# A change to a kernel

A Trainium2 kernel in Tile. Each change is traced through the code before it is run; then its result is given, and at the end why.

## The inputs

From the reference program:

~~~python
D_MODEL = 1024
BATCH = 1
SEQ = 1024
DEPTH = 1
N_MIXERS = 2
N_HYENA_LAYERS = (DEPTH + N_MIXERS - 1) // N_MIXERS
N_NA_LAYERS = DEPTH // N_MIXERS
GRID_W = 64
RMS_EPS = 1e-6
HY_SHORT_CONV = 3
HY_EMB_DIM = 33
HY_N_BANDS = (HY_EMB_DIM - 1) // 2
HY_FILTER_WIDTH = 64
HY_FAST_DECAY_PCT = 0.3
HY_SLOW_DECAY_PCT = 1.5
HY_DECAY_TARGET = 1e-2
NA_HEADS = 16
NA_HEAD_DIM = D_MODEL // NA_HEADS
NA_KH = 8
NA_KW = 16
FFN_HIDDEN = -(-8 * D_MODEL // (3 * 256)) * 256
kernel_name = "hybrid_hyena_natten_encoder"
_drawn_inputs = setup_inputs
def setup_inputs(seed: int = 0) -> dict:
    key = jax.random.key(seed)
    ks = iter(jax.random.split(key, 40))
    nrm = lambda shape, scale: scale * jax.random.normal(next(ks), shape, jnp.float32)
    D, F, NH, NN = D_MODEL, FFN_HIDDEN, N_HYENA_LAYERS, N_NA_LAYERS
    base_decay = jnp.abs(jnp.linspace(math.log(HY_DECAY_TARGET) / HY_SLOW_DECAY_PCT,
                                      math.log(HY_DECAY_TARGET) / HY_FAST_DECAY_PCT, D, dtype=jnp.float32))
    return {
        "x": nrm((BATCH, SEQ, D), 1.0),
        "norm_mix": 1.0 + nrm((DEPTH, D), 0.02),
        "norm_ffn": 1.0 + nrm((DEPTH, D), 0.02),
        "norm_final": 1.0 + nrm((D,), 0.02),
        "hy_w_in": nrm((NH, D, 3 * D), D ** -0.5),
        "hy_b_in": nrm((NH, 3 * D), 0.02),
        "hy_conv_w": nrm((NH, HY_SHORT_CONV, 3 * D), HY_SHORT_CONV ** -0.5),
        "hy_conv_b": nrm((NH, 3 * D), 0.02),
        "hy_f_w1": nrm((NH, HY_EMB_DIM, HY_FILTER_WIDTH), HY_EMB_DIM ** -0.5),
        "hy_f_b1": nrm((NH, HY_FILTER_WIDTH), 0.02),
        "hy_f_w2": nrm((NH, HY_FILTER_WIDTH, HY_FILTER_WIDTH), HY_FILTER_WIDTH ** -0.5),
        "hy_f_b2": nrm((NH, HY_FILTER_WIDTH), 0.02),
        "hy_f_w3": nrm((NH, HY_FILTER_WIDTH, HY_FILTER_WIDTH), HY_FILTER_WIDTH ** -0.5),
        "hy_f_b3": nrm((NH, HY_FILTER_WIDTH), 0.02),
        "hy_f_freq": 1.0 + nrm((NH, HY_FILTER_WIDTH), 0.02),
        "hy_f_wout": nrm((NH, HY_FILTER_WIDTH, 2 * D), HY_FILTER_WIDTH ** -0.5),
        "hy_decay": base_decay * (1.0 + nrm((NH, 2, D), 0.05)),
        "hy_skip": nrm((NH, D), 0.5),
        "hy_w_out": nrm((NH, D, D), D ** -0.5),
        "hy_b_out": nrm((NH, D), 0.02),
        "na_w_qkv": nrm((NN, D, 3 * D), D ** -0.5),
        "na_b_qkv": nrm((NN, 3 * D), 0.02),
        "na_rpb": nrm((NN, NA_HEADS, 2 * NA_KH - 1, 2 * NA_KW - 1), 0.02),
        "na_w_o": nrm((NN, D, D), D ** -0.5),
        "na_b_o": nrm((NN, D), 0.02),
        "ffn_w_gate": nrm((DEPTH, D, F), D ** -0.5),
        "ffn_w_up": nrm((DEPTH, D, F), D ** -0.5),
        "ffn_w_down": nrm((DEPTH, F, D), F ** -0.5),
    }
def setup_inputs(seed=0):
    import zlib
    import numpy as np
    out = dict(_drawn_inputs(seed))
    spreads = {}
    factors = {'norm_mix': 3.148,
     'norm_ffn': 12.898,
     'norm_final': 8.961,
     'hy_b_in': 3.52,
     'hy_conv_b': 3.364,
     'hy_f_b1': 8.0,
     'hy_f_b2': 8.0,
     'hy_f_b3': 8.0,
     'hy_f_freq': 8.0,
     'hy_decay': 3.354,
     'hy_b_out': 22.552}
    for name, (base, spread) in spreads.items():
        noise = np.random.default_rng([zlib.crc32(name.encode()), seed]).standard_normal(out[name].shape)
        drawn = base * np.exp(spread * noise) if base else spread * noise
        out[name] = __import__('jax').numpy.asarray(drawn.astype(out[name].dtype))
    for name, factor in factors.items():
        out[name] = (out[name] * factor).astype(out[name].dtype)
    return out
~~~

## The kernel

This version passes the check below. Parts that the changes do not touch are left out, as marked.

~~~python
from contextlib import ExitStack
import numpy as np
import concourse.bass as bass
import concourse.tile as tile
from concourse import mybir
from concourse.masks import make_identity
from concourse._compat import with_exitstack
F32 = mybir.dt.float32
F32R = mybir.dt.float32r
AF = mybir.ActivationFunctionType
ALU = mybir.AluOpType
AX = mybir.AxisListType
D = 1024
L = 1024
F = 2816
P = 128
NB = 8
TCKW = dict(schedule_with_timeline_sim=True)
POS = (0, 1, 3, 6, 4, 5, 7, 2)
KAPPA = float(np.sqrt(0.5))
EPS = 1e-6
MAGIC = 12582912.0
INV2PI = float(np.float32(1.0 / (2.0 * np.pi)))
PI_IN = float(np.nextafter(np.float32(np.pi), np.float32(0)))
# ... lines 25 to 55 left out
def packed(inputs, const):
    def diag2(w):
        n, c = w.shape
        o = np.zeros((2 * n, 2 * c), np.float32)
        o[:n, :c] = w
        o[n:, c:] = w
        return o
    def columns(v, n):
        return np.asarray(v).reshape(n, P).T
# ... lines 65 to 70 left out
    vec = [np.tile(np.asarray(inputs[k]).reshape(64), 2)[:, None] for k in
# ... lines 72 to 89 left out
def hyena_ffn_kernel(ctx: ExitStack, tc: tile.TileContext, a: dict, out: bass.AP):
    nc = tc.nc
    V, S, G, T = nc.vector, nc.scalar, nc.gpsimd, nc.tensor
    xv = a["x"][0].rearrange("(m j) d -> m j d", j=NB)
    ov = out[0].rearrange("(m j) d -> m j d", j=NB)
    TERMS = ((0, 0), (0, 1), (1, 0))
    sb = ctx.enter_context(tc.tile_pool(name="sb", bufs=1))
    ps = ctx.enter_context(tc.tile_pool(name="ps", bufs=2, space=bass.MemoryType.PSUM))
    def mm_psum(name):
        return ps.tile([P, 1024], F32, tag="mm", name=name)
    def cv_psum(name):
        return ps.tile([P, 1024], F32, tag="cv", name=name)
    def slot(tag, name, shape=(1024,), dt=F32):
        return sb.tile([P, *shape], dt, tag=tag, name=name)
    def small(name, *shape, tag=None, bufs=1, dt=F32):
        return sb.tile([P, *shape], dt, tag=tag or name, name=name, bufs=bufs)
    def load(dst, src):
        return nc.sync.dma_start(dst, src).ins
    def split(hi, lo, src, eng=None):
        S.copy(hi, src)
        (eng or V).tensor_tensor(lo, src, hi.bitcast(F32), ALU.subtract)
    u2 = [
        [slot(f"u{part}{th}", f"u{part}{th}", (NB, 512), F32R) for th in range(2)]
        for part in "hl"
    ]
    def gemm(pt, w, k, first, last, halves=(0, 1)):
        for ti, (wi, ui) in enumerate(TERMS):
            for h in halves:
                T.matmul(
                    pt[:, h * 512 : (h + 1) * 512],
                    w[wi],
                    u2[ui][h][:, k, :],
                    start=first and ti == 0,
                    stop=last and ti == len(TERMS) - 1,
                )
    def low_dma(hi, lo, src):
        S.activation(lo, hi.bitcast(F32), AF.Copy, scale=-1.0)
        G.dma_start(lo.bitcast(F32), src, accum_op=ALU.add)
    def split_dma(hi, lo, src):
        S.copy(hi, src)
        low_dma(hi, lo, src)
    def split_y(i, src, eng=None):
        for th in range(2):
            split(u2[0][th][:, i, :], u2[1][th][:, i, :], src[:, th * 512 : (th + 1) * 512], eng)
# ... lines 134 to 142 left out
    def rstd_of(ss, n, nm):
        w = small(nm, 32, tag=f"rs{n}", bufs=2)
        rt, r0, q = (w[:, i * n : (i + 1) * n] for i in range(3))
        S.activation(rt, ss, AF.Sqrt, bias=epst)
        return ss, rt, r0, q
    def rstd_rest(ss, rt, r0, q):
        V.reciprocal(r0, rt)
        V.scalar_tensor_tensor(q, ss, EPS, r0, ALU.add, ALU.mult)
        V.scalar_tensor_tensor(q, q, -0.5, r0, ALU.mult, ALU.mult)
        V.scalar_tensor_tensor(r0, q, 1.5, r0, ALU.add, ALU.mult)
        return r0
    w_raw, w_hl = {}, {}
    w_count = [0]
    def w_load(n, tag="wt"):
        wt = slot(tag, f"wt{n}", (NB, P))
        load(wt, a["hy_w_in"][0][:, n * P : (n + 1) * P].rearrange("(k p) c -> p k c", p=P))
        w_raw[n] = wt
    def w_high(n, tag=None):
        whl = slot(tag or f"whl{w_count[0] % 2}", f"whl{n}", (2, NB, P), F32R)
        w_count[0] += 1
        S.copy(whl[:, 0], w_raw[n])
        w_hl[n] = whl[:, 0], whl[:, 1]
    def w_low(n):
        low_dma(*w_hl[n], w_raw.pop(n))
    def w_split(n):
        w_high(n)
        w_low(n)
    z_psum = {}
    def project(n, ks, halves=(0, 1)):
        if n not in z_psum:
            z_psum[n] = mm_psum(f"z{n}")
        for k in ks:
            gemm(z_psum[n], [x[:, k, :] for x in w_hl[n]], k, k == 0, k == NB - 1, halves)
# ... lines 176 to 220 left out
    def idle_products(n):
        for _ in range(n):
            T.transpose(idle[:, 0:P], ident, ident)
    def spread_weight():
        for h in range(2):
            c = slice(h * 512, (h + 1) * 512)
            pt = cv_psum(f"gain{h}")
            T.matmul(pt[:, 0:512], rows[0:1, 1, 0:P], rows[0:1, 0, c], start=True, stop=True)
            V.tensor_scalar(gmix[:, c], pt[:, 0:512], 1.0, None, ALU.mult)
    xns, tps = {}, {}
    def square(j):
        S.activation(
            slot("sT", f"jk{j}"), xs[j], AF.Square, scale=1.0 / 32.0, accum_out=sums[:, j : j + 1]
        )
    rs = {}
    roots = {}
    def root(j, n=1):
        roots[j] = rstd_of(sums[:, j : j + n], n, f"ra{j}")
    def rstd(j, n=1):
        r = rstd_rest(*roots.pop(j))
        for q in range(n):
            rs[j + q] = r[:, q : q + 1]
    def scaled(j):
        xn = xns[j] = slot(("s0", "s1", "xz", "vz")[j % 4], f"xn{j}")
        V.scalar_tensor_tensor(xn, xs[j], rs[j], gmix, ALU.mult, ALU.mult)
    def turn_in(j):
        pt = (mm_psum if j in (0, 2) else cv_psum)(f"tp{j}")
        for k in range(NB):
            T.transpose(pt[:, k * P : (k + 1) * P], xns[j][:, k * P : (k + 1) * P], ident)
        tps[j] = pt.rearrange("p (k m) -> p k m", k=NB)
    def u_of(part, j):
        return u2[part][j // 4][:, :, j % 4 * P : (j % 4 + 1) * P]
    def u_high(j):
        S.copy(u_of(0, j), tps[j])
    def u_low(j):
        V.tensor_tensor(u_of(1, j), tps[j], u_of(0, j).bitcast(F32), ALU.subtract)
    def conv_params():
        bi, cw = cols[:, 0:24], [cols[:, 24 + 24 * i : 48 + 24 * i] for i in range(3)]
        V.tensor_tensor(beta, cw[0], cw[1], ALU.add)
        V.tensor_tensor(beta, beta, cw[2], ALU.add)
        V.tensor_tensor(beta, beta, bi, ALU.mult)
        V.tensor_tensor(beta, beta, cols[:, 96:120], ALU.add)
        V.scalar_tensor_tensor(edge[:, :, 0], cw[0], -1.0, bi, ALU.mult, ALU.mult)
        V.scalar_tensor_tensor(edge[:, :, 1], cw[2], -1.0, bi, ALU.mult, ALU.mult)
    mlp_psum = {}
    def half(t, li):
        return t[:, li // 2, li % 2 * 512 : (li % 2 + 1) * 512]
    def mlp_mm(li):
        pm = mlp_psum[li] = cv_psum(f"pmlp{li}")
        T.matmul(
            pm[:, 0:512],
            (w1, w2, w3)[li],
            feat if li == 0 else half(hnn, li - 1),
            start=True,
            stop=True,
        )
    def mlp_turns(li):
        ar = half(ark, li)
        V.tensor_scalar(ar, mlp_psum[li][:, 0:512], cols2[:, li + 1 : li + 2], turn, ALU.add, ALU.mult)
    def mlp_wrap(li):
        ar, kq = half(ark, li), half(ark, 3)
        V.tensor_scalar(kq, ar, MAGIC, None, ALU.add)
        V.scalar_tensor_tensor(ar, kq, MAGIC, ar, ALU.subtract, ALU.subtract)
    def mlp_sin(li):
        S.activation(half(hnn, li), half(ark, li), AF.Sin, scale=-2.0 * PI_IN)
    def both_mm():
        pm = mlp_psum[3] = cv_psum("pboth")
        for h in range(2):
            T.matmul(pm[:, h * 512 : (h + 1) * 512], both[:, h], half(hnn, 2), start=True, stop=True)
    def hs_parts():
        for h in range(2):
            c = slice(h * 512, (h + 1) * 512)
            pm = mlp_psum[3][:, c]
            S.copy(hs[:, c], pm)
            V.tensor_tensor(hs[64:128, c], pm[64:128], hs[64:128, c].bitcast(F32), ALU.subtract)
# ... lines 296 to 308 left out
    yd = ctx.enter_context(tc.tile_pool(name="yd", bufs=1, space=bass.MemoryType.DRAM))
    xb = yd.tile([P, NB, 1024], F32, tag="xb", name="xb")
    ydram = [yd.tile([P, 1024], F32, tag=f"yd{i}", name=f"yd{i}") for i in range(NB - 2)]
    def weights_of(n):
        return (cols[:, 24 + 24 * i + n : 25 + 24 * i + n] for i in range(3))
    def conv_base(z, n):
        _, w1_, _ = weights_of(n)
        S.activation(z, z_psum[n], AF.Identity, bias=beta[:, n : n + 1], scale=w1_)
    def conv_rest(z, n):
        w0, _, w2_ = weights_of(n)
# ... lines 319 to 329 left out
    def tap_buf():
        if not tap_bufs:
            two = slot("gg0", "taps", (2, 1024))
            tap_bufs.extend([two[:, 0], two[:, 1], slot("ct_g", "tap2")])
        n_tap[0] += 1
        return tap_bufs[(n_tap[0] - 1) % 3]
    second = {}
    def conv_dma(z, n, between=None):
        w0, _, w2_ = weights_of(n)
        pt = z_psum.pop(n)
        ta, tb = tap_buf(), tap_buf()
        S.activation(ta[:, 128:1024], pt[:, 0:896], AF.Copy, scale=w0)
        S.activation(ta[:, 1:128], pt[:, 896:1023], AF.Copy, scale=w0)
        S.copy(ta[:, 0:1], edge[:, n, 0:1])
        G.dma_start(z, ta, accum_op=ALU.add)
        if between:
            between()
        S.activation(tb[:, 0:896], pt[:, 128:1024], AF.Copy, scale=w2_)
        S.activation(tb[:, 896:1023], pt[:, 1:128], AF.Copy, scale=w2_)
        S.copy(tb[:, 1023:1024], edge[:, n, 1:2])
        second[n] = z, tb
    def second_tap(n):
        z, tb = second.pop(n)
        G.dma_start(z, tb, accum_op=ALU.add)
    def ab_tiles(tag, nm):
        ab = slot(tag, nm + "ab", (2, 2, 4, P))
        return ab[:, 0], ab[:, 1]
    def butterfly(av, bv, o, nm, packed=False):
# ... lines 358 to 361 left out
        of = o.rearrange("p r q c -> p (r q) c")
# ... lines 363 to 365 left out
        cc = ct[:, 0:4].rearrange("p (r q) c -> p r q c", r=2)
        uu, vv = ct[:, 4:6], ct[:, 6:8]
        d0, d1 = (3, 2) if packed else (2, 3)
        d1s = av[:, ::-1, d1]
        b2s = bv[:, ::-1, b2]
        steps = [
            (cc, av[:, :, 0:2], a23, ALU.add),
            (a23, av[:, :, 0:2], a23, ALU.subtract),
            (uu, bv[:, :, 1], bv[:, :, b3], om),
            (vv, bv[:, :, 1], bv[:, :, b3], op_),
            (o[:, :, 0], cc[:, :, 0], cc[:, :, 1], ALU.add),
# ... lines 377 to 380 left out
            (af[:, 1:5:3], bv[:, :, 0], b2s, ALU.subtract),
            (bf[:, 0:6:5], uu, vv[:, ::-1], ALU.add),
            (bf[:, 1:5:3], uu, vv[:, ::-1], ALU.subtract),
        ]
        for n, (dst, x, y, op) in enumerate(steps):
# ... lines 386 to 391 left out
    def run(steps, n=None):
        for x in steps:
            if x == n:
                return
    def first_level(pt, av, bv, r):
        ar, br = (t[:, r].rearrange("p j c -> p (j c)") for t in (av, bv))
        S.copy(br, pt[:, 512:1024])
        V.tensor_tensor(ar, pt[:, 0:512], br, ALU.add)
        V.tensor_tensor(br, pt[:, 0:512], br, ALU.subtract)
    F_ = {}
    fwq = slot("fwq", "fwq", (2, 2, 2, P), F32R)
    class Filter:
        def __init__(f, i):
            f.i = i
            c = slice(i * P, (i + 1) * P)
            f.fw = small(f"fw{i}", 2, P, tag="fw")
            f.dc = small(f"dc{i}", 2, P, tag="dc", bufs=2)
            src = a["hy_f_wout"][0].rearrange("k (h d) -> k h d", h=2)[:, :, c]
            load(f.fw[0:64], src)
            load(f.fw[64:128], src)
            load(f.dc, a["hy_decay"][0][:, c].partition_broadcast(P))
            F_[i] = f
        def ready(f):
            i = f.i
            f.fwh, f.fwl = fwq[:, i % 2, 0], fwq[:, i % 2, 1]
            S.copy(f.fwh, f.fw)
            S.activation(f.dc, f.dc, AF.Abs)
            f.hw = slot("hw", f"hw{i}", (NB, 2, P))
        def window(f, j):
            S.activation(f.hw[:, j], f.dc, AF.Exp, scale=negt[:, j : j + 1])
        def low(f):
            V.tensor_tensor(f.fwl, f.fw, f.fwh.bitcast(F32), ALU.subtract)
        def windows(f):
            f.ready()
            f.low()
            for j in range(NB):
                f.window(j)
# ... lines 429 to 439 left out
        def taps(f):
            for hf in range(2):
                hv = f.hw[:, 4 * hf : 4 * hf + 4].rearrange("p j h c -> p (j h c)")
                V.tensor_tensor(hv, f.ph[hf], hv, ALU.mult)
            V.memset(f.hw[0:1, 0, 1, :], 0.0)
# ... lines 445 to 454 left out
        def first(f, r):
            if r == 0:
                f.av, f.bv = ab_tiles("ab_g", f"g{f.i}")
            first_level(f.pg[r], f.av, f.bv, r)
        def butterfly(f):
            f.gg = slot("gg1", f"gg{f.i}", (2, NB, P))
            return butterfly(f.av, f.bv, f.gg, f"g{f.i}")
        def absolute(f):
            f.hv = f.hw.rearrange("p j h c -> p (j h c)")
            S.activation(f.hv, f.hv, AF.Abs)
        def norm(f):
            f.l1 = l1s[:, f.i % 2]
            for n in (1024, 512, 256):
                V.tensor_tensor(f.hv[:, 0:n], f.hv[:, 0:n], f.hv[:, n : 2 * n], ALU.add)
            V.tensor_tensor(f.l1, f.hv[:, 0:128], f.hv[:, 128:256], ALU.add)
# ... lines 470 to 473 left out
    def x1_base(b):
        z = blocks[b]
        z.xz = slot("xz", f"xz{b}")
        conv_base(z.xz, 8 + b)
    def x1_rest(b):
        conv_rest(blocks[b].xz, 8 + b)
    def v_conv(b, between=None):
        z = blocks[b]
        z.vz = slot("vz", f"vz{b}")
        conv_base(z.vz, 16 + b)
        conv_dma(z.vz, 16 + b, between)
    def x0_conv(b, last=False):
        z = blocks[b]
        z.x0 = slot("vz" if last else "x0", f"x0{b}")
        conv_base(z.x0, b)
        if last:
            conv_rest(z.x0, b)
        else:
            conv_dma(z.x0, b)
    def signal(b):
        z = blocks[b]
        z.s = slot(f"s{b % 2}", f"sig{b}")
        V.tensor_tensor(z.s, z.vz, z.xz, ALU.mult)
    def turn_signal(b):
        z = blocks[b]
        z.pst = cv_psum(f"pst{b}")
        for j in range(NB):
            T.transpose(z.pst[:, j * P : (j + 1) * P], z.s[:, j * P : (j + 1) * P], ident)
    def turned_signal(b):
        z = blocks[b]
        z.sT = slot("sT", f"sT{b}", (NB, P))
        S.copy(z.sT.rearrange("p j c -> p (j c)"), z.pst)
    def forward_mm(b):
        z = blocks[b]
        z.pp = []
        for r in range(2):
            pt = cv_psum(f"pp{b}_{r}")
            for j in range(NB):
                T.matmul(
                    pt[:, j * P : (j + 1) * P], fwd[r][:, j, :], z.sT[:, j, :], start=True, stop=True
                )
            z.pp.append(pt)
    def forward_first(b, r):
        z = blocks[b]
        if r == 0:
            z.av, z.bv = ab_tiles("ab_d", f"s{b}")
        first_level(z.pp[r], z.av, z.bv, r)
    def forward_rest(b):
        z = blocks[b]
        z.ss = slot("ss", f"ss{b}", (2, NB, P))
        return butterfly(z.av, z.bv, z.ss, f"s{b}")
    def pointwise(b):
        z, gg = blocks[b], F_[b].gg
        z.cr = slot("cr", f"cr{b}", (2, NB, P))
        V.tensor_tensor(z.cr, z.ss[:, 0:1].broadcast_to([P, 2, NB, P]), gg[:, ::-1], ALU.mult)
        V.tensor_tensor(z.ss[:, 0], z.ss[:, 1], gg[:, 0], ALU.mult)
        V.scalar_tensor_tensor(z.ss[:, 1], z.ss[:, 1], -1.0, gg[:, 1], ALU.mult, ALU.mult)
        V.tensor_tensor(z.cr, z.cr, z.ss, ALU.add)
    def inverse(b):
        z = blocks[b]
        av, bv = ab_tiles("ab_d", f"y{b}")
        V.tensor_tensor(av, z.cr[:, :, 0:4], z.cr[:, :, 4:8], ALU.add)
        V.tensor_tensor(bv, z.cr[:, :, 0:4], z.cr[:, :, 4:8], ALU.subtract)
        z.vv = slot("cr", f"vv{b}", (2, NB, P))
        run(butterfly(av, bv, z.vv, f"y{b}", packed=True))
    def inverse_mm(b):
        z = blocks[b]
        z.pn = cv_psum(f"pn{b}")
        T.matmul(z.pn[:, 0:1], F_[b].l1, ones, start=True, stop=True)
        z.py = cv_psum(f"py{b}")
        for j in range(NB):
            o = z.py[:, j * P : (j + 1) * P]
            T.matmul(o, z.vv[:, 1, POS[j], :], inv[:, 0, j, :], start=True, stop=False)
            T.matmul(o, z.vv[:, 0, POS[j], :], inv[:, 1, j, :], start=False, stop=True)
    def skip_scale(b):
        s = blocks[b].s
        S.activation(s, s, AF.Copy, scale=cols2[:, 4 + b : 5 + b])
    def scale_of(b):
        z = blocks[b]
        z.rn = small(f"rn{b}", 1, tag="rn", bufs=2)
        V.reciprocal(z.rn, z.pn[:, 0:1])
    def finish(b):
        z = blocks[b]
        if not hasattr(z, "rn"):
            scale_of(b)
        V.scalar_tensor_tensor(z.s, z.py, z.rn, z.s, ALU.mult, ALU.add)
    def gate(b):
        z = blocks[b]
        V.tensor_tensor(z.s, z.s, z.x0, ALU.mult)
        if b < NB - 2:
            load(ydram[b], z.s)
        else:
            split_y(b, z.s)
    def x_plus_bias(j):
        load(xb[:, j], xv[:, j, :])
    def add_bias(j):
        G.dma_start(xb[:, j], a["hy_b_out"].partition_broadcast(P)[:, 0, :], accum_op=ALU.add)
    def first_half(n, ti):
        piece(n, 0, 512, ti)
# ... lines 573 to 681 left out
    conv_params()
    F_[0].low()
    hs_parts()
    z0 = blocks[0]
# ... lines 686 to 691 left out
    F_[0].window(4)
    F_[0].window(5)
    F_[0].window(6)
    F_[0].window(7)
    conv_rest(z0.vz, 16)
    second_half(8, 1)
    second_half(8, 2)
    first_half(8, 2)
    def period(b):
        nxt = b + 1 < NB
        f = F_[b]
        f.taps_mm()
        x1_base(b)
        f.taps()
        early, late = (17 + b, b) if nxt else (b, None)
        project(early, (0, 1))
        if b > 0:
            second_tap(b - 1)
        x1_rest(b)
        signal(b)
        f.spectrum_mm()
        f.first(0)
        if nxt:
            w_split(b)
            w_load(9 + b)
        turn_signal(b)
        f.first(1)
        turned_signal(b)
        project(early, (2,))
        f.absolute()
        steps = f.butterfly()
        run(steps, 4)
        forward_mm(b)
        forward_first(b, 0)
        forward_first(b, 1)
        project(early, range(3, NB))
        run(steps)
        f.norm()
        if b > 0:
            skip_scale(b - 1)
            inverse_mm(b - 1)
        if nxt:
            w_split(9 + b)
            if 1 <= b <= 4:
                x_plus_bias(2 * b - 2)
                x_plus_bias(2 * b - 1)
            Filter(b + 1)
            v_conv(b + 1)
            project(b, range(NB))
        run(forward_rest(b))
        if b > 0:
            finish(b - 1)
        if nxt:
            n2 = 18 + b if b + 2 < NB else b + 1
            w_load(n2)
            F_[b + 1].windows()
            second_tap(17 + b)
        pointwise(b)
        if b > 0:
            gate(b - 1)
        inverse(b)
        if nxt:
            w_split(n2)
            if 1 <= b <= 4:
                add_bias(2 * b - 2)
                add_bias(2 * b - 1)
            if b + 2 < NB:
                w_load(b + 1)
            x0_conv(b)
            project(9 + b, range(NB))
    for b in range(NB - 1):
        period(b)
    wo = a["hy_w_out"][0].rearrange("(k p) d -> p k d", p=P)
    wo_slots = (("whl0", "gg0", "fwd01", "ab_g"), ("hw", "gg1", "ss", "ab_d"))
    wos = [[None] * 4, [None] * 4]
    wo_raw = {}
    def wo_load(h, q, tag):
        raw = wo_raw[h, q] = slot(tag, f"wo{h}{q}", (2, 512))
        load(raw, wo[:, 2 * q : 2 * q + 2, h * 512 : (h + 1) * 512])
    def wo_split(h, q):
        hl = slot(wo_slots[h][q], f"wohl{h}{q}", (2, 2, 512), F32R)
        split_dma(hl[:, 0], hl[:, 1], wo_raw.pop((h, q)))
        wos[h][q] = hl[:, 0], hl[:, 1]
    yrs = {}
    def y_load(k, t):
        yrs[k] = t
        load(t, ydram[k])
    def y_high(k):
        for th in range(2):
            S.copy(u2[0][th][:, k, :], yrs[k][:, th * 512 : (th + 1) * 512])
    def y_low(k):
        for th in range(2):
            low_dma(u2[0][th][:, k, :], u2[1][th][:, k, :], yrs[k][:, th * 512 : (th + 1) * 512])
    def out_mm(o, h, j, k, terms=range(len(TERMS))):
        th, m = divmod(j, 4)
        for ti in terms:
            yi, wi = TERMS[ti]
            T.matmul(
                o,
                u2[yi][th][:, k, m * P : (m + 1) * P],
                wos[h][k // 2][wi][:, k % 2, :],
                start=(k == 0 and ti == 0),
                stop=(k == NB - 1 and ti == len(TERMS) - 1),
            )
    PAIRS = [(j, j + 4) for j in range(4)]
    po = []
    def out_part(m, ks, terms=range(len(TERMS))):
        for k in ks:
            for q, j in enumerate(PAIRS[m]):
                out_mm(po[m][:, q * 512 : (q + 1) * 512], 0, j, k, terms)
    x1_tags = ("x0", "s0", "xz", "sT", "ct_g", "ct_d", "s1", "vz")
    x1 = {}
    def x1_load(j):
        x1[j] = slot(x1_tags[j], f"x1{j}")
        load(x1[j], xb[:, j])
    b, f = NB - 1, F_[NB - 1]
    f.taps_mm()
    x1_base(b)
    f.taps()
    project(b, (0, 1))
    second_tap(b - 1)
    wo_load(0, 0, "wt")
    wo_split(0, 0)
    y_load(0, slot("hs", "yr0"))
    x1_rest(b)
    signal(b)
    wo_load(0, 1, "xz")
    wo_load(0, 2, "wt")
    y_load(1, slot("ct_g", "yr1"))
    f.spectrum_mm()
    f.first(0)
    turn_signal(b)
    f.first(1)
    turned_signal(b)
    project(b, (2,))
    steps = f.butterfly()
    run(steps, 4)
    wo_split(0, 1)
    forward_mm(b)
    forward_first(b, 0)
    forward_first(b, 1)
    project(b, range(3, NB))
    run(steps)
    y_load(2, slot("fwd2", "yr2"))
    y_load(3, slot("sT", "yr3"))
    wo_split(0, 2)
    f.absolute()
    skip_scale(b - 1)
    f.norm()
    inverse_mm(b - 1)
    scale_of(b - 1)
    x0_conv(b, True)
    wo_load(0, 3, "xz")
    yr45 = slot("whl1", "yr45", (2, 1024))
    y_load(4, yr45[:, 0])
    y_load(5, yr45[:, 1])
    wo_load(1, 0, "wt")
    po += [mm_psum("po00"), mm_psum("po01"), cv_psum("po02")]
    for k in range(6):
        y_high(k)
        y_low(k)
        for m in range(3):
            out_part(m, (k,), (0, 1))
    wo_split(0, 3)
    run(forward_rest(b))
    pointwise(b)
    for k in range(6):
        for m in range(3):
            out_part(m, (k,), (2,))
    finish(b - 1)
    gate(b - 1)
    wo_split(1, 0)
    x1_load(4)
    gffn = slot("fwd2", "gffn")
    load(gffn, a["norm_ffn"].partition_broadcast(P)[:, 0, :])
    x1_load(2)
    x1_load(3)
    wo_load(1, 1, "whl1")
    x1_load(0)
    x1_load(1)
    inverse(b)
    skip_scale(b)
    wo_load(1, 2, "wt")
    wo_load(1, 3, "hs")
    wo_split(1, 1)
    x1_load(5)
    out_part(0, (6,), (0, 2))
    out_part(1, (6,), (0, 2))
    out_part(0, (6,), (1,))
    inverse_mm(b)
    out_part(1, (6,), (1,))
    out_part(2, (6,))
    finish(b)
    gate(b)
    wo_split(1, 2)
    x1_load(7)
    x1_load(6)
    po.append(cv_psum("po03"))
    out_part(3, range(7))
    wo_split(1, 3)
    S.sqrt(warm, ones)
    NF = F // P
    NP = NF // 2
    HD = [yd.tile([P, NP, 512], F32, tag=f"hd{i}", name=f"hd{i}") for i in range(7)]
    X1D = [yd.tile([P, 1024], F32, tag=f"xd{j}", name=f"xd{j}") for j in range(NB)]
    wg, wu, wd = a["ffn_w_gate"][0], a["ffn_w_up"][0], a["ffn_w_down"][0]
    def store(dst, src):
        G.dma_start(dst, src)
    sq2a = small("sq2", NB, 2)
    sq2 = [sq2a[:, j] for j in range(NB)]
    def x1_half(j, h, o):
        c = slice(h * 512, (h + 1) * 512)
        V.tensor_tensor(x1[j][:, c], x1[j][:, c], o, ALU.add)
        S.activation(
            slot("junk", f"jq{j}{h}", (512,)),
            x1[j][:, c],
            AF.Square,
            scale=1.0 / 32.0,
            accum_out=sq2[j][:, h : h + 1],
        )
        load(X1D[j][:, c], x1[j][:, c])
    for m in range(4):
        out_part(m, (NB - 1,))
        for q, j in enumerate(PAIRS[m]):
            x1_half(j, 0, po[m][:, q * 512 : (q + 1) * 512])
    hyena.close()
    tops, rqs = {}, {}
    def t_op(nm, hi_tag, lo_tags):
        hi = slot(hi_tag, f"{nm}h", (4, 512), F32R)
        if len(lo_tags) == 1:
            lo = [slot(lo_tags[0], f"{nm}l", (4, 512), F32R)]
        else:
            lo = [slot(t, f"{nm}l{i}", (2, 512), F32R) for i, t in enumerate(lo_tags)]
        tops[nm] = (hi, lo)
    def norm_begin(j):
        w = rqs[j] = small(f"rq{j}", 32, tag="rs1", bufs=2)
        V.scalar_tensor_tensor(w[:, 0:1], sq2[j][:, 1:2], EPS, sq2[j][:, 0:1], ALU.add, ALU.add)
        S.sqrt(w[:, 1:2], w[:, 0:1])
    def norm_end(j):
        sc, rt, r0, q = (rqs[j][:, i : i + 1] for i in range(4))
        V.reciprocal(r0, rt)
        V.scalar_tensor_tensor(q, sc, -0.5, r0, ALU.mult, ALU.mult)
        V.tensor_tensor(q, q, r0, ALU.mult)
        V.scalar_tensor_tensor(r0, q, 1.5, r0, ALU.add, ALU.mult)
        for h in range(2):
            d = x1[j][:, h * 512 : (h + 1) * 512]
            V.scalar_tensor_tensor(d, d, r0, gffn[:, h * 512 : (h + 1) * 512], ALU.mult, ALU.mult)
    def normed(j):
        norm_begin(j)
        norm_end(j)
    def turned(j):
        pt = cv_psum(f"tp{j}")
        for k in range(NB):
            T.transpose(pt[:, k * P : (k + 1) * P], x1[j][:, k * P : (k + 1) * P], ident)
        return pt.rearrange("p (k m) -> p k m", k=NB)
    def cols_of(m):
        return slice(m * P, (m + 1) * P)
    def top_left(m, pt):
        ms = cols_of(m)
        S.copy(u2[0][0][:, :, ms], pt)
        S.copy(x1[m].rearrange("p (k m) -> p k m", k=NB), pt)
        return lambda: V.tensor_tensor(
            u2[1][0][:, :, ms], pt, u2[0][0][:, :, ms].bitcast(F32), ALU.subtract
        )
    class Right:
        def __init__(t, m, pt):
            t.m, t.ms, t.pt = m, cols_of(m), pt
            if m < 3:
                tt = slot("inv", f"tt{m}", (4, 4, P))
                t.t3, t.t2, t.t1, t.t4 = (tt[:, i] for i in range(4))
            else:
                ta, tb = slot("s1", "tta", (2, 4, P)), slot("xz", "ttb", (2, 4, P))
                t.t3, t.t2, t.t1, t.t4 = ta[:, 0], ta[:, 1], tb[:, 0], tb[:, 1]
            t.left = x1[m].rearrange("p (i k m) -> p i k m", i=2, k=4)
            t.b12, t.b22 = pt[:, 0:4], pt[:, 4:8]
        def sums12(t):
            S.copy(t.t3, t.b12)
            V.tensor_tensor(t.t1, t.b12, t.left[:, 0], ALU.subtract)
            V.tensor_tensor(t.t2, t.b22, t.t1, ALU.subtract)
        def sum3(t):
            V.tensor_tensor(t.t3, t.b22, t.t3, ALU.subtract)
        def sum4(t):
            V.tensor_tensor(t.t4, t.left[:, 1], t.t2, ALU.subtract)
        def high(t, nm):
            S.copy(tops[nm][0][:, :, t.ms], t.src(nm))
        def src(t, nm):
            return {"T1": t.t1, "T2": t.t2, "T3": t.t3}[nm]
        def low(t, nm, eng):
            hi, lo = tops[nm]
            n = 4 // len(lo)
            for x, l in enumerate(lo):
                ks = slice(x * n, (x + 1) * n)
                if eng is None:
                    low_dma(hi[:, ks, t.ms], l[:, :, t.ms], t.src(nm)[:, ks])
                else:
                    eng.tensor_tensor(
                        l[:, :, t.ms], t.src(nm)[:, ks], hi[:, ks, t.ms].bitcast(F32), ALU.subtract
                    )
        def part(t, nm, eng):
            t.high(nm)
            t.low(nm, eng)
        def t4_high(t):
            S.copy(u2[0][1][:, 0:4, t.ms], t.t4)
        def t4_low(t, eng):
            hi, lo = (u2[x][1][:, 0:4, t.ms] for x in range(2))
            if eng is None:
                low_dma(hi, lo, t.t4)
            else:
                eng.tensor_tensor(lo, t.t4, hi.bitcast(F32), ALU.subtract)
        def b22_high(t):
            S.copy(u2[0][1][:, 4:8, t.ms], t.b22)
        def b22_low(t):
            V.tensor_tensor(
                u2[1][1][:, 4:8, t.ms], t.b22, u2[0][1][:, 4:8, t.ms].bitcast(F32), ALU.subtract
            )
    def top_sums(m, pt):
        t = Right(m, pt)
        t.sums12()
        t.sum3()
        t.part("T2", V)
        t.sum4()
        t.part("T3", G)
        t.part("T1", G)
        t.t4_high()
        t.t4_low(G)
        t.b22_high()
        return t.b22_low
    def b_op(nm):
        if nm in tops:
            hi, lo = tops[nm]
            n = 4 // len(lo)
            return lambda k: (hi[:, k, :], lo[k // n][:, k % n, :])
        th, k0 = {"B11": (0, 0), "B21": (0, 4), "B22": (1, 4), "T4": (1, 0)}[nm]
        return lambda k: (u2[0][th][:, k0 + k, :], u2[1][th][:, k0 + k, :])
    OPS = ("fwd2", "vz", "s1", "sT", "xz")
    RAW = ("x0", "ct_g", "s0", "ct_d")
    n_op, n_raw, n_unit = [0], [0], [0]
    def w_op(nm, src):
        t = slot(OPS[n_op[0] % len(OPS)], nm, (2, 4, P), F32R)
        n_op[0] += 1
        split(t[:, 0], t[:, 1], src)
        return t
    class Unit:
        def __init__(u, i, w, nm):
            u.nm, u.early = f"{nm}{i}", {}
            raw = []
            for kh in range(2):
                r = slot(RAW[n_raw[0] % 4], f"{nm}r{i}{kh}", (4, 256))
                n_raw[0] += 1
                load(
                    r,
                    w[kh * 512 : (kh + 1) * 512, i * 256 : (i + 1) * 256].rearrange(
                        "(k p) f -> p k f", p=P
                    ),
                )
                raw.append(r)
            u.a11, u.a21 = raw[0][:, :, 0:P], raw[0][:, :, P : 2 * P]
            u.a12, u.a22 = raw[1][:, :, 0:P], raw[1][:, :, P : 2 * P]
        def begin(u, early=False):
            n = n_unit[0] % 2
            n_unit[0] += 1
            u.s_tag = ("ab_d", "ss")[n]
            if not early:
                u.sum_tiles()
            u.uu = slot(("gg1", "hw")[n], f"{u.nm}u", (3, 512))
            ab, u.dc = mm_psum(f"{u.nm}ab"), cv_psum(f"{u.nm}dc")
            u.pa, u.pb, u.pd, u.pc = ab[:, 0:512], ab[:, 512:1024], u.dc[:, 0:512], u.dc[:, 512:1024]
        def sum_tiles(u):
            t = slot(u.s_tag, f"{u.nm}s", (4, 4, P))
            u.s = [t[:, q] for q in range(4)]
        def split_sum_tiles(u):
            ta, tb = slot("fwq", f"{u.nm}sa", (2, 4, P)), slot(u.s_tag, f"{u.nm}sb", (2, 4, P))
            u.s = [ta[:, 0], ta[:, 1], tb[:, 0], tb[:, 1]]
        def product(u, pt, x, src, bn, first, t=None, ks=range(4)):
            t = w_op(f"{u.nm}{x}", src) if t is None else t
            b = b_op(bn)
            for k in ks:
                for ti, (wi, ui) in enumerate(TERMS):
                    T.matmul(
                        pt,
                        t[:, wi, k, :],
                        b(k)[ui],
                        start=first and k == 0 and ti == 0,
                        stop=k == 3 and ti == len(TERMS) - 1,
                        skip_group_check=not first,
                    )
        def p1(u, t=None):
            u.product(u.pa, "a", u.a11, "B11", True, t)
        def p1_out(u):
            S.copy(u.uu[:, 0], u.pa)
        def p2(u, t=None, ks=range(4)):
            u.product(u.pa, "b", u.a12, "B21", False, t, ks)
        def sum1(u):
            V.tensor_tensor(u.s[0], u.a21, u.a22, ALU.add)
        def sum2(u):
            V.tensor_tensor(u.s[1], u.s[0], u.a11, ALU.subtract)
        def sums(u):
            u.sum1()
            u.sum2()
        def sum3(u):
            V.tensor_tensor(u.s[2], u.a11, u.a21, ALU.subtract)
        def sum4(u):
            V.tensor_tensor(u.s[3], u.a12, u.s[1], ALU.subtract)
        def middle(u, early=False):
            if not early:
                u.product(u.pb, "f", u.s[1], "T2", True)
                V.tensor_tensor(u.uu[:, 1], u.uu[:, 0], u.pb, ALU.add)
                u.sum3()
                u.product(u.pc, "g", u.s[2], "T3", True)
            V.tensor_tensor(u.uu[:, 2], u.uu[:, 1], u.pc, ALU.add)
            u.product(u.pd, "e", u.s[0], "T1", True)
        def end_products(u, out):
            V.tensor_tensor(out[:, 2], u.uu[:, 2], u.pd, ALU.add)
            u.product(u.pc, "d", u.a22, "T4", False, u.early.get("d"))
            u.product(u.pd, "c", u.s[3], "B22", False)
        def end_sums(u, out):
            u2b = u.uu[:, 1:2].broadcast_to([P, 2, 512])
            V.tensor_tensor(out[:, 0:2], u2b, u.dc.rearrange("p (q c) -> p q c", q=2), ALU.add)
        def end(u, out, early=False):
            if not early:
                u.sum4()
            u.end_products(out)
            u.end_sums(out)
    seq = (0, 4, 1, 5, 2, 3, 6, 7)
    turns, late = {}, []
    def turn(j):
        turns[j] = turned(j)
    def post(j):
        late.append(top_left(j, turns[j]) if j < 4 else top_sums(j % 4, turns[j]))
    def post_late():
        while late:
            late.pop(0)()
    def early_op(t, src):
        split_dma(t[:, 0], t[:, 1], src)
        return t
    with tc.manual_schedule(
        engines={mybir.EngineType.PE, mybir.EngineType.DVE, mybir.EngineType.Activation}
    ):
        pts = {}
        for n, j in enumerate(seq):
            if n % 4 < 2:
                pts[n % 2] = mm_psum(f"po1{n}")
            hf = n // 2 % 2
            o = pts[n % 2][:, hf * 512 : (hf + 1) * 512]
            for k in range(NB):
                out_mm(o, 1, j, k)
            if n == 1:
                t_op("T1", "ab_g", ("gg0",))
                t_op("T2", "cr", ("fwd01",))
                t_op("T3", "whl1", ("hs", "wt"))
            if 1 <= n <= 6:
                turn(seq[n - 1])
            if n == 7:
                turn(6)
                pq = slot("ss", "pq", (2, 2, 4, P), F32R)
                early_op(pq[:, 0], ug.a12)
                S.copy(pq[:, 1, 0], uu_.a12)
            x1_half(j, 1, o)
            if n < 7:
                post_late()
                if n == 6:
                    ug.sum2()
                normed(j)
            if 1 <= n <= 6:
                post(seq[n - 1])
            if n == 3:
                ug = Unit(0, wg, "wg")
            if n == 4:
                uu_ = Unit(0, wu, "wu")
                pre = slot("whl0", "pre", (2, 2, 4, P), F32R)
                early_op(pre[:, 0], ug.a11)
            if n == 5:
                early_op(pre[:, 1], uu_.a11)
                ug.s_tag = "ab_d"
                ug.split_sum_tiles()
                ug.sum1()
            if n == 6:
                post_late()
        ug.begin(True)
        uu_.begin(True)
        ug.sum3()
        norm_begin(7)
        low_dma(pq[:, 1, 0], pq[:, 1, 1], uu_.a12)
        r6 = Right(2, turns[6])
        r6.sums12()
        norm_end(7)
        r6.high("T2")
        r6.b22_high()
        r6.high("T1")
        r6.low("T1", None)
        ug.p1(pre[:, 0])
        uu_.p1(pre[:, 1])
        r6.sum3()
        r6.low("T2", V)
        ug.p1_out()
        ug.early = {"f": w_op("wg0f", ug.s[1])}
        turn(7)
        r6.sum4()
        r6.high("T3")
        r6.low("T3", None)
        r6.b22_low()
        r7 = Right(3, turns[7])
        r7.sums12()
        r6.t4_high()
        r6.t4_low(None)
        uu_.p1_out()
        r7.sum3()
        ug.p2(pq[:, 0])
        uu_.p2(pq[:, 1], (0, 1))
        r7.part("T2", V)
        ug.early["g"] = w_op("wg0g", ug.s[2])
        r7.part("T3", V)
        r7.part("T1", V)
        r7.sum4()
        ug.early["e"] = w_op("wg0e", ug.s[0])
        ug.product(ug.pb, "f", None, "T2", True, ug.early["f"])
        r7.t4_high()
        r7.b22_high()
        r7.t4_low(V)
        V.tensor_tensor(ug.uu[:, 1], ug.uu[:, 0], ug.pb, ALU.add)
        r7.b22_low()
        ug.product(ug.pc, "g", None, "T3", True, ug.early["g"])
        uu_.p2(pq[:, 1], (2, 3))
        V.tensor_tensor(ug.uu[:, 2], ug.uu[:, 1], ug.pc, ALU.add)
        ug.product(ug.pd, "e", None, "T1", True, ug.early["e"])
        ug.early["d"] = w_op("wg0d", ug.a22)
        ug.sum4()
        uu_.sum_tiles()
        uu_.sums()
        uu_.early["f"] = w_op("wu0f", uu_.s[1])
        ug.early["c"] = w_op("wg0c", ug.s[3])
        uu_.sum3()
        uu_.early["g"] = w_op("wu0g", uu_.s[2])
        g0 = slot("inv", "g0", (4, 512))
        ug.product(ug.pc, "d", None, "T4", False, ug.early["d"])
        V.tensor_tensor(g0[:, 3], ug.uu[:, 2], ug.pd, ALU.add)
        uu_.product(uu_.pb, "f", None, "T2", True, uu_.early["f"])
        S.activation(g0[:, 0], ug.pa, AF.Silu)
        uu_.sum4()
        V.tensor_tensor(uu_.uu[:, 1], uu_.uu[:, 0], uu_.pb, ALU.add)
        ug.product(ug.pd, "c", None, "B22", False, ug.early["c"])
        ug.end_sums(g0[:, 1:4])
        uu_.product(uu_.pc, "g", None, "T3", True, uu_.early["g"])
    held = []
    def pair(i, ug=None, uu_=None):
        early = ug is not None
        g = g0 if early else slot("inv", f"g{i}", (4, 512))
        if not early:
            ug = Unit(i, wg, "wg")
            ug.begin()
            ug.p1()
            ug.p1_out()
            ug.sums()
            ug.middle()
            ug.p2()
            S.activation(g[:, 0], ug.pa, AF.Silu)
            ug.end(g[:, 1:4])
        S.activation(g[:, 1:4], g[:, 1:4], AF.Silu)
        if not early:
            uu_ = Unit(i, wu, "wu")
            uu_.begin()
            uu_.p1()
            uu_.p1_out()
            uu_.sums()
            uu_.middle()
            uu_.p2()
        else:
            uu_.middle(True)
        uc = slot("whl0", f"uc{i}", (3, 512))
        V.tensor_tensor(g[:, 0], g[:, 0], uu_.pa, ALU.mult)
        uu_.end(uc, early)
        V.tensor_tensor(g[:, 1:4], g[:, 1:4], uc, ALU.mult)
        inner(i, g, store)
    def inner(i, g, put):
        a11, a21, a12, a22 = (g[:, q] for q in range(4))
        sx = slot("whl0", f"sx{i}", (3, 512))
        put(HD[0][:, i, :], a11)
        put(HD[1][:, i, :], a12)
        put(HD[3][:, i, :], a22)
        V.tensor_tensor(sx[:, 0], a21, a22, ALU.add)
        V.tensor_tensor(a21, a11, a21, ALU.subtract)
        V.tensor_tensor(sx[:, 1], sx[:, 0], a11, ALU.subtract)
        V.tensor_tensor(sx[:, 2], a12, sx[:, 1], ALU.subtract)
        put(HD[4][:, i, :], sx[:, 0])
        put(HD[5][:, i, :], sx[:, 1])
        put(HD[6][:, i, :], a21)
        put(HD[2][:, i, :], sx[:, 2])
    def last_pair(i):
        g = slot("inv", f"g{i}", (4, 512))
        ug, uu = Unit(i, wg, "wg"), Unit(i, wu, "wu")
        ug.begin()
        uu.begin()
        ug.p1()
        ug.p1_out()
        ug.sums()
        tf = w_op(f"{ug.nm}f", ug.s[1])
        uu.p1()
        uu.p1_out()
        ug.product(ug.pb, "f", None, "T2", True, tf)
        V.tensor_tensor(ug.uu[:, 1], ug.uu[:, 0], ug.pb, ALU.add)
        ug.sum3()
        ug.product(ug.pc, "g", ug.s[2], "T3", True)
        V.tensor_tensor(ug.uu[:, 2], ug.uu[:, 1], ug.pc, ALU.add)
        ug.p2()
        S.activation(g[:, 0], ug.pa, AF.Silu)
        ug.product(ug.pd, "e", ug.s[0], "T1", True)
        uu.sums()
        uu.product(uu.pb, "f", uu.s[1], "T2", True)
        V.tensor_tensor(uu.uu[:, 1], uu.uu[:, 0], uu.pb, ALU.add)
        ug.end(g[:, 1:4])
        S.activation(g[:, 1:4], g[:, 1:4], AF.Silu)
        uu.sum3()
        uu.product(uu.pc, "g", uu.s[2], "T3", True)
        V.tensor_tensor(uu.uu[:, 2], uu.uu[:, 1], uu.pc, ALU.add)
        uu.p2()
        V.tensor_tensor(g[:, 0], g[:, 0], uu.pa, ALU.mult)
        uu.product(uu.pd, "e", uu.s[0], "T1", True)
        uc = slot("whl0", f"uc{i}", (3, 512))
        uu.end(uc)
        V.tensor_tensor(g[:, 1:4], g[:, 1:4], uc, ALU.mult)
        inner(i, g, lambda *x: held.append(x))
    ctx.enter_context(tc.manual_schedule(engines={mybir.EngineType.SP}))
    for i in range(NP - 1):
        pair(i, *((ug, uu_) if i == 0 else ()))
    with tc.manual_schedule(engines={mybir.EngineType.PE}):
        last_pair(NP - 1)
    wds = []
    for t, n in (
        ("cr", 1), ("fwd01", 1), ("whl1", 1), ("ab_g", 1), ("gg0", 1), ("uh0", 2), ("ul0", 2), ("uh1", 2),
    ):
        tl = slot(t, f"wd{len(wds)}", (n, 4, 512))
        wds += [tl[:, q] for q in range(n)]
    B11, B12, B21, B22 = range(4)
    behind = []
    def load_quad(x, i, put=load):
        f, d = divmod(x, 2)
        put(wds[i][:, x], wd[i * 256 + f * P : i * 256 + (f + 1) * P, d * 512 : (d + 1) * 512])
    y1t = slot("ul1", "y1t", (4, 1024))
    y1 = [y1t[:, j] for j in range(4)]
    def load_y1(r, c, put=load):
        for q in range(4):
            j, cs = 4 * r + q, slice(c * 512, (c + 1) * 512)
            put(y1[j][:, cs], X1D[j][:, cs])
    for i in range(NP):
        load_quad(B11, i)
        if i == 4:
            load(*held.pop(0))
    for x in held:
        load(*x)
    for i in range(NP):
        load_quad(B12, i)
        if i == 3:
            load_y1(0, 0)
    SETS = (
        (("gg1",), ("ab_d",)),
        (("hw",), ("ss",)),
        (("inv",), ("whl0",)),
        (("x0", "ct_g"), ("s0", "ct_d")),
    )
    HRAW = ("hs", "wt", "fwd2", "s1")
    n_b = [0]
    BATCH = [(i, min(2, NP - i)) for i in range(0, NP, 2)]
    def hi_lo(tags, nm):
        if len(tags) == 1:
            t = slot(tags[0], nm, (2, 2, 512), F32R)
            return t[:, 0], t[:, 1]
        return tuple(slot(t, nm + t, (2, 512), F32R) for t in tags)
    def operands(nm, hx, wsrc, i, n):
        b = n_b[0]
        n_b[0] += 1
        c = (0, 3, 1, 0, 3, 1)[b] if b < 6 else (b - 1) % 3
        hr = slot(HRAW[b % len(HRAW)], f"hr{nm}{i}", (2, 512))
        store(hr[:, 0:n], HD[hx][:, i : i + n, :])
        for _ in range(2):
            if behind and b >= 12:
                behind.pop(0)()
        ho = hi_lo(SETS[c][0], f"ho{nm}{i}")
        split(ho[0][:, 0:n], ho[1][:, 0:n], hr[:, 0:n])
        wo_ = hi_lo(SETS[c][1], f"wo{nm}{i}")
        for q in range(n):
            split(wo_[0][:, q], wo_[1][:, q], wsrc(i + q))
        return ho, wo_
    def mms(pt, ho, wo_, q, n, fresh, first, last):
        for x in range(n):
            for ti, (hi_, wi) in enumerate(TERMS):
                T.matmul(
                    pt,
                    ho[hi_][:, x, q * P : (q + 1) * P],
                    wo_[wi][:, x, :],
                    start=fresh and first and x == 0 and ti == 0,
                    stop=last and x == n - 1 and ti == len(TERMS) - 1,
                    skip_group_check=not fresh,
                )
    def product2(nm, banks, hx, wsrc, fresh, done, held=0):
        late = len(BATCH) - held
        for bi, (i, n) in enumerate(BATCH[:late]):
            ho, wo_ = operands(nm, hx, wsrc, i, n)
            for q in range(4):
                mms(banks[q], ho, wo_, q, n, fresh, bi == 0, bi == len(BATCH) - 1)
        rest = [(operands(nm, hx, wsrc, i, n), n) for i, n in BATCH[late:]]
        with ExitStack() as order:
            if held:
                order.enter_context(
                    tc.manual_schedule(
                        engines={
                            mybir.EngineType.PE,
                            mybir.EngineType.DVE,
                            mybir.EngineType.Activation,
                        }
                    )
                )
            for q in (0, 2, 1, 3) if held else range(4):
                for x, ((ho, wo_), n) in enumerate(rest):
                    mms(banks[q], ho, wo_, q, n, fresh, False, x == len(rest) - 1)
                done(q)
    def four(fn, nm):
        ts = [fn(f"{nm}{x}") for x in range(2)]
        return [ts[q // 2][:, q % 2 * 512 : (q % 2 + 1) * 512] for q in range(4)]
    def add(dst, x, y):
        V.tensor_tensor(dst, x, y, ALU.add)
    def into(banks, r, c, then=None):
        def done(q):
            d = y1[4 * r + q][:, c * 512 : (c + 1) * 512]
            add(d, d, banks[q])
            if then:
                then(q)
        return done
    def wq(x):
        return lambda i: wds[i][:, x]
    def less(dst, x, y):
        def src(i):
            w = wds[i]
            V.tensor_tensor(w[:, dst], w[:, x], w[:, y], ALU.subtract)
            return w[:, dst]
        return src
    sqs = small("sqs", 8)
    def square(j, c, e):
        S.activation(
            slot("junk", f"jf{j}{c}", (512,)),
            y1[j][:, c * 512 : (c + 1) * 512],
            AF.Square,
            scale=1.0 / 32.0,
            accum_out=e,
        )
    def right(j):
        d = y1[j][:, 512:1024]
        square(j, 1, sqs[:, j : j + 1])
        V.tensor_tensor(d, d, gfin[:, 512:1024], ALU.mult)
    def scale(j):
        w = small(f"rf{j}", 5, tag="rsf", bufs=2)
        e, sc, rt, r0, q = (w[:, i : i + 1] for i in range(5))
        square(j, 0, e)
        V.scalar_tensor_tensor(sc, e, EPS, sqs[:, j : j + 1], ALU.add, ALU.add)
        S.sqrt(rt, sc)
        V.reciprocal(q, rt)
        V.scalar_tensor_tensor(q, sc, q, rt, ALU.mult, ALU.add)
        V.reciprocal(r0, q)
        a, b = y1[j][:, 0:512], y1[j][:, 512:1024]
        S.activation(b, b, AF.Copy, scale=r0)
        V.scalar_tensor_tensor(a, a, r0, gfin[:, 0:512], ALU.mult, ALU.mult)
        (S if j == NB - 1 else nc.sync).dma_start(ov[:, j, 512:1024], b)
        load(ov[:, j, 0:512], a)
# ... lines 1454 to 1465 left out
    def later(*x):
        behind.append(lambda: store(*x))
# ... lines 1468 to 1470 left out
    by = four(cv_psum, "by")
# ... lines 1472 to 1475 left out
    by = four(cv_psum, "bz")
    product2("p2", by, 1, wq(B21), True, into(by, 0, 0, scale))
    product2("p4", bx, 3, less(B21, B21, B12), False, into(bx, 1, 0, lambda q: scale(4 + q)), 3)
_INS = [
    "x", "norm_mix", "norm_ffn", "norm_final", "hy_w_in", "hy_f_wout", "hy_decay", "hy_w_out",
    "hy_b_out", "ffn_w_gate", "ffn_w_up", "ffn_w_down",
]
def kernel(**inputs):
# ... lines 1484 to 1491 left out
    for name, arr in data.items():
        key = f"in_{name}_dram"
        arrays[key] = arr
        args[name] = nc.dram_tensor(
            key, arr.shape, mybir.dt.from_np(arr.dtype), kind="ExternalInput"
        ).ap()
    out = nc.dram_tensor("out_0_dram", (1, L, D), F32, kind="ExternalOutput").ap()
# ... lines 1499 to 1503 left out
~~~

## The check

Each version is built for the chip and then run in the instruction-level simulator with its race detector on. The run must end, and the outputs must be finite and agree with the reference within bounds. A version can fail by a data race, a semaphore race, a deadlock, NaN or inf, wrong values, a read of memory that it has not written, or a refusal by the build. The simulator fills memory that was never written with NaN and refuses most reads of bytes that still belong to an earlier tile. Tile gives a tile its slot at its first write; tiles of one tag take their slots in the order in which the code first writes them, while other ready work may be reordered; a deadlock over slots is found when the kernel is built.

## Change 1, to the kernel above

~~~diff
--- before.py
+++ after.py
@@ -889,6 +889,7 @@
     po.append(cv_psum("po03"))
     out_part(3, range(7))
     wo_split(1, 3)
+    S.activation(gffn, gffn, AF.Copy, scale=2.0)
     S.sqrt(warm, ones)
     NF = F // P
     NP = NF // 2
@@ -929,10 +930,9 @@
         S.sqrt(w[:, 1:2], w[:, 0:1])
     def norm_end(j):
         sc, rt, r0, q = (rqs[j][:, i : i + 1] for i in range(4))
-        V.reciprocal(r0, rt)
-        V.scalar_tensor_tensor(q, sc, -0.5, r0, ALU.mult, ALU.mult)
-        V.tensor_tensor(q, q, r0, ALU.mult)
-        V.scalar_tensor_tensor(r0, q, 1.5, r0, ALU.add, ALU.mult)
+        V.reciprocal(q, rt)
+        V.scalar_tensor_tensor(q, sc, q, rt, ALU.mult, ALU.add)
+        V.reciprocal(r0, q)
         for h in range(2):
             d = x1[j][:, h * 512 : (h + 1) * 512]
             V.scalar_tensor_tensor(d, d, r0, gffn[:, h * 512 : (h + 1) * 512], ALU.mult, ALU.mult)
@@ -964,10 +964,14 @@
                 t.t3, t.t2, t.t1, t.t4 = ta[:, 0], ta[:, 1], tb[:, 0], tb[:, 1]
             t.left = x1[m].rearrange("p (i k m) -> p i k m", i=2, k=4)
             t.b12, t.b22 = pt[:, 0:4], pt[:, 4:8]
-        def sums12(t):
+        def copy3(t):
             S.copy(t.t3, t.b12)
+        def sums2(t):
             V.tensor_tensor(t.t1, t.b12, t.left[:, 0], ALU.subtract)
             V.tensor_tensor(t.t2, t.b22, t.t1, ALU.subtract)
+        def sums12(t):
+            t.copy3()
+            t.sums2()
         def sum3(t):
             V.tensor_tensor(t.t3, t.b22, t.t3, ALU.subtract)
         def sum4(t):
@@ -1147,6 +1151,8 @@
                 early_op(pq[:, 0], ug.a12)
                 S.copy(pq[:, 1, 0], uu_.a12)
             x1_half(j, 1, o)
+            if n == 5:
+                early_op(pre[:, 0], ug.a11)
             if n < 7:
                 post_late()
                 if n == 6:
@@ -1159,7 +1165,6 @@
             if n == 4:
                 uu_ = Unit(0, wu, "wu")
                 pre = slot("whl0", "pre", (2, 2, 4, P), F32R)
-                early_op(pre[:, 0], ug.a11)
             if n == 5:
                 early_op(pre[:, 1], uu_.a11)
                 ug.s_tag = "ab_d"
@@ -1186,29 +1191,32 @@
         ug.p1_out()
         ug.early = {"f": w_op("wg0f", ug.s[1])}
         turn(7)
-        r6.sum4()
         r6.high("T3")
         r6.low("T3", None)
+        uu_.p1_out()
+        ug.p2(pq[:, 0])
+        uu_.p2(pq[:, 1], (0, 1))
+        r7 = Right(3, turns[7])
+        r7.sums2()
+        r7.high("T2")
+        r7.copy3()
+        r7.low("T2", V)
+        r7.sum3()
+        ug.early["g"] = w_op("wg0g", ug.s[2])
+        r7.part("T3", V)
         r6.b22_low()
-        r7 = Right(3, turns[7])
-        r7.sums12()
+        r6.sum4()
+        r7.high("T1")
         r6.t4_high()
         r6.t4_low(None)
-        uu_.p1_out()
-        r7.sum3()
-        ug.p2(pq[:, 0])
-        uu_.p2(pq[:, 1], (0, 1))
-        r7.part("T2", V)
-        ug.early["g"] = w_op("wg0g", ug.s[2])
-        r7.part("T3", V)
-        r7.part("T1", V)
+        r7.low("T1", V)
+        ug.product(ug.pb, "f", None, "T2", True, ug.early["f"])
+        V.tensor_tensor(ug.uu[:, 1], ug.uu[:, 0], ug.pb, ALU.add)
         r7.sum4()
         ug.early["e"] = w_op("wg0e", ug.s[0])
-        ug.product(ug.pb, "f", None, "T2", True, ug.early["f"])
         r7.t4_high()
         r7.b22_high()
         r7.t4_low(V)
-        V.tensor_tensor(ug.uu[:, 1], ug.uu[:, 0], ug.pb, ALU.add)
         r7.b22_low()
         ug.product(ug.pc, "g", None, "T3", True, ug.early["g"])
         uu_.p2(pq[:, 1], (2, 3))
~~~

### Trace

1. The diff, hunk by hunk.
 - a) `S.activation(gffn, gffn, AF.Copy, scale=2.0)` is added before `S.sqrt(warm, ones)`: in place, tag `fwd2`, fp32.
 - b) `norm_end`: the four-op refinement becomes reciprocal, fused multiply-add, reciprocal over `q`, `r0`, `rt`, `sc` (tag `rs1`).
 - c) `Right.sums12` is split into `copy3` (ACT, `t3`) and `sums2` (DVE, `t1` then `t2`); `sums12` still calls both.
 - d) `early_op(pre[:, 0], ug.a11)` moves from trip n=4 to trip n=5 (tag `whl0`).
 - e) After `turn(7)` the r6, r7, `ug` and `uu_` calls are reordered. Among the tags involved: `xz`, `s1`, `inv`, `sT`, `vz`, and the PSUM tags `cv` and `mm`.

2. Hunk a, operands and order. `gffn = slot("fwd2", "gffn")` is [P, 1024] fp32, and `load(gffn, a["norm_ffn"]...)` writes all of it before the scaling. ACT may read and write SBUF with an immediate scale. The readers are the two `V.scalar_tensor_tensor(d, d, r0, gffn[...])` calls in `norm_end`, all traced later, so the tile history orders load, scaling and reads. Is the scaling applied once? It stands outside every loop, so the factor is exactly 2.

3. Hunk b, values. `norm_begin` puts sc = ss + EPS in `w[:, 0:1]` and rt = sqrt(sc) in `w[:, 1:2]`. Now q = 1/rt, then q = sc·q + rt ≈ 2·sqrt(sc), and r0 = 1/q ≈ 0.5/sqrt(sc). Multiplying by 2·gffn restores the scale. For sc = 4: q = 0.5, then 4·0.5 + 2 = 4, r0 = 0.25, and 0.25·2 = 0.5 = 1/sqrt(4). `scale(j)` uses the same three operations. In-place `q` is elementwise on a [P,1] column, and `rt` is a tensor input. The numbers agree.

4. Hunk d. `pre` is made at n=4 by `slot("whl0", "pre", ...)` and first written at n=5. At n=5 the moved call follows `x1_half(j, 1, o)`, and `early_op(pre[:, 1], uu_.a11)` comes later in that trip. `ug` exists since n=3. Its first reader, `ug.p1(pre[:, 0])`, is after the loop, so both halves are written in time.

5. Hunk c alone. r6 still calls `sums12`, which issues `copy3` and then `sums2` as before. For r7, `sums2` needs only `b12`, `b22` and `left`. `r7.high("T2")` reads `t2`, written by `sums2`; `r7.copy3()` writes `t3` before `r7.sum3()` updates it. No value is read before its producer.

6. Hunk e, PSUM. `cv` has two slots. `tp6` and `tp7` are first written by the turns; `ug.dc` is first written by the product "g". Its slot comes from `tp6`, whose last read is `r6.b22_low()`, still ahead of "g" in code. `uu_.dc` needs `tp7`, whose last read `r7.b22_low()` precedes the `uu_` "g" product. The moved "f" product goes to `ug.pb`, a different bank from `pa`, after both moved `p2` calls. `ug.p1_out()` and `uu_.p1_out()` each stay ahead of their own `p2`. These orders close.

7. Hunk e, SBUF tags. Which slots does r7 take? With m = 3: `ta, tb = slot("s1", "tta", ...), slot("xz", "ttb", ...)`, and `t.t1, t.t4 = tb[:, 0], tb[:, 1]`. The pool `sb` has `bufs=1`, so `xz` is one slot. The first write of `ttb` is the first line of `sums2`: `V.tensor_tensor(t.t1, t.b12, t.left[:, 0], ALU.subtract)`. The first write of `tta` is the next line, to `t2`.

8. Who held `s1` and `xz` before? `x1_tags = ("x0", "s0", "xz", "sT", "ct_g", "ct_d", "s1", "vz")`. So `s1` held x1[6], whose last read is `turn(6)` at n=7, safely earlier. `xz` held x1[2]. The sequence is (0, 4, 1, 5, 2, 3, 6, 7), so `post(2)` at n=5 calls `top_left(2, ...)`, which rewrites x1[2] with the turned block for later use. Who reads it? `r6 = Right(2, turns[6])` sets `t.left = x1[2].rearrange(...)`. `r6.sums12()` reads `left[:, 0]`; `r6.sum4()` reads `left[:, 1]` in `V.tensor_tensor(t.t4, t.left[:, 1], t.t2, ALU.subtract)`.

9. Is that last read before the first write of `ttb`? Old order: `turn(7)`, `r6.sum4()`, ..., `r7 = Right(3, ...)`, `r7.sums12()`. x1[2] was finished, and `ttb` could take `xz`. New order: `turn(7)`, `r6.high("T3")`, `r6.low("T3", None)`, `uu_.p1_out()`, the `p2` calls, `r7.sums2()`, ..., `r7.part("T3", V)`, `r6.b22_low()`, `r6.sum4()`. The read of x1[2] now comes after the first write of `ttb`.

10. Could the scheduler move `r6.sum4()` ahead? Both operations are on DVE, inside `tc.manual_schedule(engines={PE, DVE, Activation})`, which pins DVE to code order. `r7.sums2()` op 1 waits for slot `xz`; that slot is released only once all accessors of x1[2] are done, `r6.sum4()` among them; and `r6.sum4()` stands behind op 1 on DVE. That is a cycle of two instructions on one engine.

11. Could x1[2] be dropped sooner, making this an overwritten read instead? The release depends on every traced accessor, and `x1[2]` is never re-bound, so the `sum4` read remains an accessor. The allocator therefore withholds the slot and does not hand it over early.

12. Remaining reorderings. `wg0e` takes `s1` as the third `w_op`; the last read of `tta`, in `r7.sum4()`, is ahead of it. `wg0g` takes `vz` (x1[7]), last read by `turn(7)`. `wg0d` takes `sT` (x1[3]) after `r7.sum4()`. `wu0f` takes `xz` after `r7.t4_low(V)`. `g0` takes `inv` after `r6.t4_low(None)`. Only `xz` under r7 is inverted.

13. Weighing. The rewritten normalisation is numerically sound and the PSUM reuse closes. The `xz` slot is the certain fault: x1[2] still has `r6.sum4()` to come when `ttb` asks for its slot, with DVE order fixed. It does not depend on timing or on omitted lines, and should be met as a slot deadlock while the kernel is built.

Verdict before the run: it deadlocks (chance of passing: 3 in 100).

### Result

The version deadlocked.

~~~text
DeadlockException: Deadlock detected!
Tile wgr11_4616 (needed by I-4617, InstDMACopy from kernel.py::107) is waiting for a slot of tag 'ct_g' of pool 'sb' (bufs=1); all of that tag's slots are held by wgr01_4093.
Tile wg1s_4618 (needed by I-4656, InstTensorTensor from kernel.py::1096) is waiting for a slot of tag 'ab_d' of pool 'sb' (bufs=1); all of that tag's slots are held by wg0sb_4219.
Tile ttb_4403 (needed by I-4404, InstTensorTensor from kernel.py::970) is waiting for a slot of tag 'xz' of pool 'sb' (bufs=1); all of that tag's slots are held by x12_3672.
If the tiles on a line above must be live at the same time, raise bufs= for their tag or give some of them another tag.
  line 1507, in kernel: with tile.TileContext(nc, **TCKW) as tc:
~~~

## Trying a fix

Step 9 found this fault: `ttb_4403`, asked for by I-4404 at line 970, is the `xz` tile of `r7.sums2()`, and `x12_3672` is x1[2], still owed to `r6.sum4()`. The `ct_g` and `ab_d` lines follow from that stall. The read must precede `r7`.

~~~diff
--- before.py
+++ after.py
@@ -1197,4 +1197,5 @@
         ug.p2(pq[:, 0])
         uu_.p2(pq[:, 1], (0, 1))
+        r6.sum4()
         r7 = Right(3, turns[7])
         r7.sums2()
@@ -1206,5 +1207,4 @@
         r7.part("T3", V)
         r6.b22_low()
-        r6.sum4()
         r7.high("T1")
         r6.t4_high()
~~~

`r6.sum4()` now reads x1[2] before `r7.sums2()` first writes `ttb`, so `xz` can be released in DVE order. Its operands `left[:, 1]` and `t2` are ready by then, and `t4` has its own quarter of `tt2` until `r6.t4_low(None)`. No tile or byte is added. The other tags, `s1`, `vz`, `sT`, `inv` and `cv`, keep last reads before their successors; a second fault hidden by the early stop is the remaining risk, and looks small. Chance of passing: 91 in 100.

The patched version passed the check.

The run confirms that the slot cycle is gone and that nothing behind it fails the check; it was not run on a chip. The patch cures the fault for the check. It gives up only the later place of `r6.sum4()`, behind r7's sums and T3. Directly after `turn(7)`, its place before the change, it would also precede the first write of `ttb`. The change's other hunks passed together with it, so none is proven alone.

## Why change 1 failed

For a tag with one slot (`bufs=1`), the last use of the old tile, through a view as well, has to precede the first write of the next tile of that tag when one engine in code order makes both. The rule comes from the account of slots under "The check" and from `tc.manual_schedule`, which fixes DVE's order.

Before the change, `r6.sum4()` stood directly after `turn(7)`, ahead of `r7.sums12()`, and this protected the slot.

On a chip. The build stops while the instructions are being ordered, so no program exists and nothing reaches a chip.

The trace in hindsight. The verdict before the run was right, and steps 7 to 10 decided it.

The patched version keeps the scaling of `gffn`, the new reciprocal form and the moved `early_op`. Its pass agrees with steps 2, 3 and 4, though it tests those hunks together and not singly.

To carry over. When calls are reordered inside a manually scheduled block, list for each single-slot tag the last use of the old tile, views such as `t.left` included, and check that it does not stand behind the first write of the next tile of that tag, either in one engine's fixed order or through waits that lead over another engine.
